# Gated MLP, delta-rule and memory-attention block with normalised output projection

A Trainium2 kernel in Tile, and a series of changes to it. Each change is traced through the code, then its result is given.

The kernel first projects a 256-row memory to keys and values in 16 k-steps, while the 2048-wide rows of x are normalised, transposed and split into F32R high and low parts. Each large product is three matmuls on such parts, accumulated in PSUM banks that `acc` and `dnr` divide between them, and the wide projections are built from seven block products with sums and differences. The delta-rule branch inverts its triangular matrices by blocks: `levels` merges 32-wide blocks into 64-wide and then 128-wide ones, handling even and odd matrices side by side in one tile. PE does the matmuls and transposes, the scalar and vector engines evacuate and scale, and DMAs go out on the sync, pool and scalar queues. A `Plan` object takes each instruction with a rank and an optional gate, and the framework adds the semaphores that follow from reads and writes of tiles.

## The inputs

The reference program's inputs, by name, type and shape:

~~~text
x: float32 [1, 1024, 2048]
mem: float32 [1, 256, 2048]
ln_g: float32 [1, 2048]
w_in: float32 [1, 2048, 6672]
gmlp_ln_g: float32 [1, 512]
gmlp_ln_b: float32 [1, 512]
gmlp_ws: float32 [1, 4, 128, 128]
gmlp_bs: float32 [1, 4, 128]
conv_w: float32 [1, 4, 3072]
dn_a_log: float32 [1, 8]
dn_dt_bias: float32 [1, 8]
dn_norm_g: float32 [1, 128]
mem_norm_g: float32 [1, 2048]
w_mem_kv: float32 [1, 2048, 1024]
w_out: float32 [1, 2048, 2048]
final_g: float32 [2048]
~~~

## The kernel

This version passes the check below. Parts that the changes do not touch are left out, as marked.

~~~python
import heapq
import math
from contextlib import ExitStack, contextmanager
import concourse.bass as bass
import concourse.tile as tile
from concourse import mybir
from concourse._compat import with_exitstack
F32 = mybir.dt.float32
F32R = mybir.dt.float32r
AF = mybir.ActivationFunctionType
ALU = mybir.AluOpType
AX = mybir.AxisListType
PSUM = bass.MemoryType.PSUM
DRAM = bass.MemoryType.DRAM
P = 128
D = 2048
KT = D // P
NQ = 4
SEQ = 1024
HT = 512
NT = HT // P
NMEM = 256
GW, DW, XW = 512, 1024, 512
NG, NH, NX = 4, 8, 4
EPS = 1e-6
C_U, C_V, C_Z = 0, GW, 2 * GW
C_Q = 3 * GW
C_K = C_Q + DW
C_DV = C_K + DW
C_DZ = C_DV + DW
C_AB = C_DZ + DW
C_CQ = C_AB + 2 * NH
C_CZ = C_CQ + XW
KP = 4
NEG = -1.0e30
# ... lines 36 to 39 left out
    def __init__(self, plan, eng, ns):
        self.plan, self.eng, self.ns = plan, eng, ns
    def __getattr__(self, name):
        fn = getattr(self.ns, name)
        return lambda *a, **k: self.plan.add(self.eng, name, fn, a, k)
class Plan:
    SEEN = {"pe": 55.0, "act": 35.0, "dve": 35.0, "pool": 78.0, "sp": 60.0}
    SLACK = 600.0
    OVERLAP = {"pe": 0.0, "act": 90.0, "dve": 80.0, "pool": 50.0, "sp": 0.0}
    PACKET = (8.5, 0.0368)
    QUEUES = 16
    DMA_FIXED = 2900.0
    SWITCH = 250.0
    TABLES = {AF.Exp: "exp", AF.Silu: "silu", AF.Gelu_apprx_tanh: "gelu"}
    TABLE_LOAD = 1500.0
    STAY = 1.5
    URGENT, LATE = 2.0, 1000.0
# ... lines 57 to 71 left out
    def rank(self, cls):
        old, self.cls = self.cls, cls
        yield
        self.cls = old
    @contextmanager
    def behind(self, op):
        old, self.gate = self.gate, op
        yield
        self.gate = old
    @contextmanager
    def together(self):
        self.bundle = []
        yield
        self.bundle = None
# ... lines 86 to 294 left out
):
# ... lines 296 to 298 left out
    sb = ctx.enter_context(tc.tile_pool(name="sb", bufs=1))
    ps = ctx.enter_context(tc.tile_pool(name="ps", bufs=1, space=PSUM))
    dr = ctx.enter_context(tc.tile_pool(name="dr", bufs=1, space=DRAM))
    R = Plan(nc)
    V, S, G, PE, Q = R.dve, R.act, R.pool, R.pe, R.sp
    rank, behind = R.rank, R.behind
    def C(shape, name, dt=F32):
        return sb.tile(list(shape), dt, name=name, tag=name)[:]
    def DT(shape, name, dt=F32):
        return dr.tile(list(shape), dt, name=name, tag=name)[:]
    class Ring:
        def __init__(self, tag, n, shape, pool=sb, dt=F32):
            self.bufs = [pool.tile(list(shape), dt, name=f"{tag}{i}", tag=f"{tag}{i}")[:] for i in range(n)]
            if pool is sb:
                R.users.update({b.tensor.name: [] for b in self.bufs})
            self.i = 0
        def __call__(self):
            self.i += 1
            return self.bufs[(self.i - 1) % len(self.bufs)]
    class Slots:
        def __init__(self, tag, n, shape):
            self.tag, self.turn, self.shape, self.i, self.made = tag, range(n), list(shape), 0, [None] * n
        def __call__(self, dt=F32, slot=None):
            k = self.turn[self.i % len(self.turn)] if slot is None else slot
            t = sb.tile(self.shape, dt, name=f"{self.tag}_{self.i}", tag=f"{self.tag}s{k}")[:]
# ... lines 324 to 328 left out
    def heir(old, name, tag, n=4 * HT, dt=F32):
        t = sb.tile([P, n], dt, name=name, tag=tag)[:]
        R.users[t.tensor.name] = []
        R.heir[t.tensor.name] = old.tensor.name
        return t
    def bc(ap, n):
        return ap.unsqueeze(ap.ndim).to_broadcast(list(ap.shape) + [n])
    def rep(ap, n):
        return ap.unsqueeze(1).to_broadcast([ap.shape[0], n, ap.shape[1]])
    def tok(ap):
        return ap.rearrange("p (t c) -> p t c", c=P)
    ahq = [C([P, NT, 4, P], f"ahi{q}", F32R) for q in range(NQ)]
    alq = [C([P, NT, 4, P], f"alo{q}", F32R) for q in range(NQ)]
    for t in (*ahq, *alq):
        R.users[t.tensor.name] = []
    ahi = [ahq[k // 4][:, :, k % 4] for k in range(KT)]
    alo = [alq[k // 4][:, :, k % 4] for k in range(KT)]
    wraw = Ring("wraw", 2, [P, 2 * HT])
    whi = Ring("whi", 2, [P, 2 * HT], dt=F32R)
    wlo = Ring("wlo", 2, [P, 2 * HT], dt=F32R)
    kvraw = [*wraw.bufs]
    kvhi, kvlo = [*whi.bufs], [*wlo.bufs]
    et = [C([P, HT], f"et{i}") for i in range(2)]
    ring = {t: Slots(t, 2, [P, HT]) for t in ("kT", "qT", "vs", "kd", "ai")}
    twin = {t: C([P, 2 * HT], f"{t}w") for t in ring}
    whole_of = {t.tensor.name: t for t in twin.values()}
    ring |= {t: Slots(t, 2, [P, 2 * HT]) for t in ("inv", "gt")}
    ring["ut"] = Ring("ut", 2, [P, 2 * HT])
    ring["E"] = Ring("E", 2, [P, HT])
    ring["tn"] = Ring("tn", 4, [P, HT])
    ring["xr"] = Ring("xr", 3, [P, HT + 3])
    ring["hs"] = Ring("hs", 4, [P, 10, NT])
    jk = C([P, 2 * HT], "jk", mybir.dt.bfloat16)
    small = Ring("small", 8, [P, 8])
    acc = [ps.tile([P, HT], F32, name=f"acc{i}", tag=f"acc{i}")[:] for i in range(4)]
    dnr = Ring("dn", 4, [P, HT], pool=ps)
    turn = {"dn": 0}
    h0_d = DT([KT // 2, P, 2 * HT], "h0d")
    hT_d = DT([NH // 2, P, 2 * HT], "hTd")
    ident, ones, utri = (C([P, P], n) for n in ("ident", "ones", "utri"))
    G.memset(ones, 1.0)
    G.memset(ident, 0.0)
# ... lines 371 to 374 left out
    def rsqrt_to(o, a):
        with rank(1):
            G.tensor_tensor(out=o, in0=a, in1=mhalf[:, : a.shape[1]], op=ALU.pow)
    def split_to(hi, lo, src, eng):
        S.copy(hi, src)
        eng.tensor_tensor(out=lo, in0=src, in1=hi, op=ALU.subtract)
    def mm(a, lhs, rhs, start, stop, cls=9):
        with rank(cls):
            return PE.matmul(a, lhs, rhs, start=start, stop=stop, skip_group_check=True)
    def triple(a, l, r, start, stop, cls=9):
        mm(a, l[0], r[0], start, False, cls)
        mm(a, l[0], r[1], False, False, cls)
        return mm(a, l[1], r[0], False, stop, cls)
    def ahl(k):
        return ahi[k], alo[k]
    def joined(ts):
        out, i = [], 0
        while i < len(ts):
            w = whole_of.get(ts[i].tensor.name)
            out.append(ts[i] if w is None else w)
            i += 1 if w is None else 2
        return out
    def row_scale(xq):
        s = small()
        parts = joined(xq)
        for c, t in enumerate(parts):
            S.activation(jk[:, 0 : t.shape[1]], t, AF.Square, accum_out=s[:, c : c + 1])
        V.tensor_reduce(s[:, 4:5], s[:, 0 : len(parts)], axis=AX.X, op=ALU.add)
        V.tensor_scalar(s[:, 4:5], s[:, 4:5], 1.0 / D, EPS, op0=ALU.mult, op1=ALU.add)
        rsqrt_to(s[:, 5:6], s[:, 4:5])
        return s[:, 5:6]
    def halves(t):
        n = t.shape[1] // 2
        return [t[:, i * n : (i + 1) * n] for i in range(2)]
    def row_tiles(tag):
        return [ring[tag](), ring[tag](), *halves(twin[tag])]
    def rows_of(d, q, tt):
        return d[2 * q : 2 * q + 2, :, tt * 2 * P : (tt + 1) * 2 * P].rearrange("j p n -> p j n")
    def twos_of(t):
        return t.rearrange("p (j n) -> p j n", j=2)
    R.late = R.LATE
    kvraw += [ring["ut"]() for _ in range(2)]
    mem_rows = [row_tiles("kT"), row_tiles("qT")]
    x_rows = {}
    whole_of.update((t.tensor.name, t) for t in ring["ut"].bufs)
    def load_mem(q):
        for mt in range(2):
            Q.dma_start(mem_rows[mt][q], mem[mt * P : (mt + 1) * P, q * HT : (q + 1) * HT])
    def kv_parts(k):
        n = XW if k == 0 else 2 * XW
        return [slice(i, i + n) for i in range(0, 2 * XW, n)]
    def load_kv(k):
        for i, sl in enumerate(kv_parts(k)[::-1]):
            (S if (k, i) == (0, 0) else Q).dma_start(kvraw[k % 4][:, sl], w_mem_kv[k * P : (k + 1) * P, sl])
    def load_x(tt, tag, after=(None,) * 4):
        x_rows[tt] = row_tiles(tag)
        for c in range(4):
            with behind(after[c] or R.gate), rank(2.8):
                Q.dma_start(x_rows[tt][c], x[tt * P : (tt + 1) * P, c * HT : (c + 1) * HT])
    y1 = C([P, 2 * NT, 32], "y1")
    rows = y1.rearrange("p c m -> p (c m)")[:, 0:P]
    mrow = rows[0:16]
    with rank(2):
# ... lines 438 to 444 left out
    with rank(3):
        load_mem(2)
        load_mem(3)
    va, ka = dnr.bufs[0:2], acc
    flip = dnr.bufs[2:4]
    def spare():
        turn["dn"] = 1 - turn["dn"]
        return flip[turn["dn"]]
    def warm(n):
        t = spare()
        for _ in range(n):
            PE.matmul(t[:, 0:P], ones, ones, start=True, stop=True)
    turn["dn"] = 1
    warm(7)
    pt = acc[3]
    PE.transpose(pt[:, 0:32], rows[0:32], ident[0:32, 0:32])
    gcol = C([P, 32], "gcol")
    with rank(1):
        V.tensor_copy(gcol, pt[:, 0:32])
    def times_g(o, tp, q):
        V.tensor_tensor(out=o, in0=tp, in1=bc(gcol[:, 16 + 4 * q : 20 + 4 * q], P), op=ALU.mult)
    def spread_mem(q):
        h, l = (ring[t](F32R).rearrange("p (k n) -> p k n", k=4) for t in ("gt", "inv"))
        for mt in range(2):
            tp = spare()
            for k in range(4):
                PE.transpose(tp[:, k * P : (k + 1) * P], mem_rows[mt][q][:, k * P : (k + 1) * P], ident)
            sl = slice(mt * P, (mt + 1) * P)
            with rank(2):
                split_to(h[:, :, sl], l[:, :, sl], tok(tp), V)
        return h, l
    def prep(tt, put, bank, order=range(NQ)):
        xq = x_rows[tt]
        r = row_scale(xq)
        for q in order:
            if H0 <= tt < NT:
                V.tensor_scalar(xq[q], xq[q], r, None, op0=ALU.mult)
            else:
                S.activation(xq[q], xq[q], AF.Copy, scale=r)
            tp = bank()
            for k in range(4):
                PE.transpose(tp[:, k * P : (k + 1) * P], xq[q][:, k * P : (k + 1) * P], ident)
            put(q, tok(tp))
    H0 = NT // 2
    def first_ab(tt):
        return ka[tt][:, NMEM : NMEM + P]
    def decay_rows(a, q, t, start):
        with R.together():
            for j in range(4):
                k = 4 * q + j
                PE.matmul(a[j * 32 : (j + 1) * 32], abw[:, k * 16 : k * 16 + 32], t[:, j],
                          start=start, stop=q == NQ - 1, skip_group_check=True)
    def put0(tt):
        def put(q, tp):
            t = tok(ring["tn"]())
            with rank(1):
                times_g(t, tp, q)
            with rank(2):
                split_to(ahq[q][:, tt], alq[q][:, tt], t, V)
            if tt < H0:
                decay_rows(first_ab(tt), q, t, False)
            with rank(5):
                Q.dma_start(rows_of(h0_d, q, tt), twos_of(t.rearrange("p k c -> p (k c)")))
        return put
    rm = []
    kvmark = []
    abw = C([P, HT], "abw")
    G.memset(abw[:, KT * 16 : KT * 16 + 16], 0.0)
    mhl = [spread_mem(0)]
    warm(2)
    for k in range(KT):
        mh, ml = mhl[k // 4]
        if k >= 4:
            with rank(3):
                load_kv(k)
        hi, lo = kvhi[k % 2], kvlo[k % 2]
        with rank(2):
            for sl in kv_parts(k)[::-1]:
                raw = kvraw[k % 4][:, sl]
                if k == 0:
                    V.tensor_scalar(hi[:, sl], raw, gcol[:, k : k + 1], None, op0=ALU.mult)
                else:
                    S.activation(hi[:, sl], raw, AF.Copy, scale=gcol[:, k : k + 1])
                V.scalar_tensor_tensor(lo[:, sl], raw, gcol[:, k : k + 1], hi[:, sl], op0=ALU.mult, op1=ALU.subtract)
        kk = k % 4
        for mt in range(2):
            sl = slice(mt * P, (mt + 1) * P)
            triple(va[mt], (mh[:, kk, sl], ml[:, kk, sl]), (hi[:, XW:], lo[:, XW:]), k == 0, k == KT - 1)
        for h in range(NX):
            sl = slice(h * P, (h + 1) * P)
            triple(ka[h][:, :NMEM], (hi[:, sl], lo[:, sl]), (mh[:, kk], ml[:, kk]), k == 0, False)
        kvmark.append(R.ops[-1])
        if k == 0:
            with behind(kvmark[-1]), rank(2):
                G.dma_start(abw[:, 0 : KT * 16].rearrange("p (k c) -> p k c", c=16),
                            w_in[:, C_AB : C_AB + 16].rearrange("(k p) c -> p k c", p=P))
        if k in (1, 4, 8):
            with behind(kvmark[-1]):
                mhl.append(spread_mem(len(mhl)))
        if k == 1:
            load_x(0, "vs", kvmark[1:2] * 4)
        if k == 3:
            for mt in range(2):
                rm.append(C([P, 1], f"rm{mt}"))
                V.tensor_copy(rm[mt], row_scale(mem_rows[mt]))
        if k == 4:
            load_x(1, "kd", kvmark[4:5] * 4)
        if k == 5:
            prep(0, put0(0), spare)
        if k == 7:
            dg, rmb = (ring["E"]()[:, 0:NMEM] for _ in range(2))
            for mt in range(2):
                V.tensor_scalar(dg[:, mt * P : (mt + 1) * P], ident, rm[mt], None, op0=ALU.mult)
            pt = spare()
            PE.matmul(pt[:, 0:NMEM], ones, dg, start=True, stop=True)
            S.copy(rmb, pt[:, 0:NMEM])
        if k == 9:
            prep(1, put0(1), spare)
            load_x(2, "kT", (kvmark[6], kvmark[7], kvmark[7], kvmark[8]))
        if k == 13:
            load_x(3, "qT", (kvmark[10], kvmark[11], kvmark[11], kvmark[12]))
            with rank(2):
                prep(2, put0(2), spare, (2, 3, 0, 1))
    kv_d = DT([2, NX, P, NMEM], "kvd")
    with rank(1):
        kfs = [t[:, i * NMEM : (i + 1) * NMEM] for t in et for i in range(2)]
        for h in range(NX):
            V.tensor_tensor(out=kfs[h], in0=ka[h][:, :NMEM], in1=rmb, op=ALU.mult)
    for h in range(NX):
        with rank(2.5):
            G.dma_start(kv_d[0, h], kfs[h])
    for mt in range(2):
        t = ring[("ai", "kd")[mt]]()
        with rank(1):
            S.activation(t, va[mt], AF.Copy, scale=rm[mt])
        with rank(2.5):
            G.dma_start(kv_d[1, :, :, mt * P : (mt + 1) * P].rearrange("h p e -> p h e"), tok(t))
    with rank(2):
        prep(3, put0(3), spare, (2, 3, 0, 1))
    sums0 = ring["xr"].bufs[1][:, 0:HT]
    with rank(2):
        for tt in range(H0):
            S.copy(sums0[:, tt * P : (tt + 1) * P], first_ab(tt))
    R.gate = kvmark[8]
    with rank(2.5):
        for at, n, src in ((0, 96, conv_w.rearrange("k (c p) -> (k c) p", p=P)),
                           (96, 4, gmlp_ln_g[0].rearrange("(c p) -> c p", p=P)),
                           (100, 4, gmlp_ln_b[0].rearrange("(c p) -> c p", p=P)), (104, 1, dn_norm_g)):
            G.dma_start(rows[at : at + n], src)
        dtb = C([P, NH], "dtb")
        G.dma_start(dtb, dn_dt_bias[0].partition_broadcast(P))
        nal = C([P, NH], "nal")
        G.dma_start(nal, dn_a_log[0].partition_broadcast(P))
    R.gate = kvmark[-1]
    G.affine_select(out=utri, in_=ones, compare_op=ALU.is_ge, fill=0.0, base=0,
                    pattern=[[1, P]], channel_multiplier=-1)
    with rank(3.5):
        S.activation(nal, nal, AF.Exp)
        V.tensor_scalar(nal, nal, -1.0, None, op0=ALU.mult)
        pt = dnr.bufs[3]
        PE.transpose(pt[:, 0:105], rows[0:105], ident[0:105, 0:105])
        cw = C([P, 96], "cw")
        col2 = C([P, 9], "col2")
# ... lines 608 to 614 left out
    NJ = NH // 2
# ... lines 616 to 628 left out
    def over(bufs):
        r = Ring("", 0, None)
        r.bufs = bufs
        return r
    def blk(w, k, c0):
        return w[k * P : (k + 2) * P, c0 : c0 + HT].rearrange("(u p) c -> p u c", u=2)
    def left_sums(tt, q):
        a = room()
        c, d = x_rows[NT + tt][q], x_rows[NT + tt][q + 2]
        V.tensor_tensor(out=tok(a), in0=ahq[q][:, tt], in1=alq[q][:, tt], op=ALU.add)
        V.tensor_tensor(out=d, in0=c, in1=d, op=ALU.add)
        V.tensor_tensor(out=c, in0=a, in1=c, op=ALU.subtract)
        V.tensor_tensor(out=a, in0=d, in1=a, op=ALU.subtract)
        for i, t in ((1, a), (0, d), (2, c)):
            Q.dma_start(rows_of(s_all[i], q, tt), twos_of(t))
    def prep1(i):
        def put(q, tp):
            t = x_rows[NT + i][q]
            times_g(tok(t), tp, q)
            if q >= NQ // 2:
                Q.dma_start(rows_of(hT_d, q - NQ // 2, i), twos_of(t))
        prep(NT + i, put, work)
    def silu(a):
        with rank(1):
            S.activation(a, a, AF.Silu)
    def gelu(a, o):
        with rank(1):
            S.activation(o, a, AF.Gelu_apprx_tanh)
    abt = C([P, NT, 2 * NH], "abt")
    gr = C([NT * NH, P], "gr")
    y2 = C([P, 2 * NT, 64], "y2")
    steps = C([P, HT], "steps")
    spares = over([states[:, 0:HT], states[:, HT:], steps] + [t.rearrange("p c m -> p (c m)") for t in (y2, tblk)])
    r3, ww = ([steps[:, i * P : (i + 1) * P] for i in two] for two in ((0, 1), (2, 3)))
    scs = [C([P, 7, NT, NH], f"sc{hf}") for hf in range(2)]
    sct = C([P, 5, NT, NH], "sct")
    gcs = [DT([NH, HT], f"gcd{hf}") for hf in range(2)]
    scan_banks, work = dnr.bufs[0:2], over(dnr.bufs[2:4])
    def decay_split():
        a = work()[:, 0 : H0 * P]
        with R.together():
            for i, part in enumerate((ahi, alo)):
                for q in range(NQ):
                    for j in range(4):
                        k = 4 * q + j
                        PE.matmul(a[j * 32 : (j + 1) * 32], abw[:, k * 16 : k * 16 + 32],
                                  part[k][:, H0:].bitcast(F32), start=i == q == 0, stop=i == 1 and q == NQ - 1)
        S.copy(sums0[:, H0 * P :], a)
    def decays(hf, a, bank):
        NU, M = NT * NH, P
        ab = a
        sc = scs[hf]
        beta, gg, gc, egl, edk, ngb, w0 = (sc[:, i] for i in range(7))
        w1, w2, w3, w4, egc = (sct[:, i] for i in range(5))
        tp = bank()
        for tt in range(NT):
            PE.transpose(tp[:, tt * M : tt * M + M], ab[:, tt * P : (tt + 1) * P], ident[0:M, 0:M])
        with rank(R.cls):
            V.tensor_reduce(abt, tp[:, 0 : NT * M].rearrange("p (t g c) -> p t c g", t=NT, c=4 * NH)[:, :, 0 : 2 * NH], axis=AX.X, op=ALU.add)
            S.activation(beta, abt[:, :, NH:], AF.Tanh, scale=0.5)
            V.tensor_scalar(beta, beta, 1.0, 0.5, op0=ALU.add, op1=ALU.mult)
            V.tensor_tensor(out=w0, in0=abt[:, :, 0:NH], in1=rep(dtb, NT), op=ALU.add)
            S.activation(w1, w0, AF.Abs)
            S.activation(w1, w1, AF.Exp, scale=-1.0)
            V.tensor_scalar(w2, w1, 2.0, None, op0=ALU.add)
            V.reciprocal(w2, w2)
            V.tensor_tensor(out=w2, in0=w1, in1=w2, op=ALU.mult)
            V.tensor_tensor(out=w3, in0=w2, in1=w2, op=ALU.mult)
            V.tensor_scalar(w4, w3, 1.0 / 15.0, None, op0=ALU.mult)
            for c in (13.0, 11.0, 9.0, 7.0, 5.0, 3.0):
                V.scalar_tensor_tensor(w4, w4, 1.0 / c, w3, op0=ALU.add, op1=ALU.mult)
            V.scalar_tensor_tensor(w4, w4, 1.0, w2, op0=ALU.add, op1=ALU.mult)
            V.tensor_scalar(w0, w0, 0.0, None, op0=ALU.max)
            V.scalar_tensor_tensor(w0, w4, 2.0, w0, op0=ALU.mult, op1=ALU.add)
            V.tensor_tensor(out=gg, in0=w0, in1=rep(nal, NT), op=ALU.mult)
            dp = bank()
            ggf = gg.rearrange("p t h -> p (t h)")
            PE.matmul(dp[:, 0:NU], utri, ggf, start=True, stop=True)
            PE.matmul(dp[:, NU : 2 * NU], ones, ggf, start=True, stop=True)
            gcf = gc.rearrange("p t h -> p (t h)")
            V.tensor_copy(gcf, dp[:, 0:NU])
            S.activation(egl.rearrange("p t h -> p (t h)"), dp[:, NU : 2 * NU], AF.Exp)
            V.tensor_tensor(out=edk.rearrange("p t h -> p (t h)"), in0=dp[:, NU : 2 * NU], in1=gcf,
                            op=ALU.subtract)
            S.activation(edk, edk, AF.Exp)
            S.activation(egc, gc, AF.Exp)
            V.tensor_scalar(ngb, egc, -1.0, None, op0=ALU.mult)
            V.tensor_scalar(w0, gc, -1.0, None, op0=ALU.mult)
            tp = bank()
            byh = sct[:, 0].rearrange("p t h -> p (t h)")
            V.tensor_copy(byh.rearrange("p (h t) -> p t h", t=NT), dp[:, 0:NU].rearrange("p (t h) -> p t h", h=NH))
            PE.transpose(tp[0:NU, 0:P], byh, ident)
            V.tensor_copy(gr, tp[0:NU, 0:P])
            Q.dma_start(gcs[hf].rearrange("h (t p) -> (h t) p", p=P), gr)
    todo = []
    begun = {}
    def to_tokens(*pairs):
        with R.together():
            for src, tp in pairs:
                for tt in range(NT):
                    PE.transpose(tp[:, tt * P : (tt + 1) * P], src[:, tt * P : (tt + 1) * P], ident)
        return [tok(tp) for src, tp in pairs]
    def conv(which, h, hf, o):
# ... lines 732 to 745 left out
        V.scalar_tensor_tensor(o, t, 1.0, o, op0=ALU.add, op1=ALU.mult)
    def by_token(o, src, scale):
        for tt in range(NT):
            S.activation(o[:, tt], src[:, tt], AF.Copy, scale=scale[:, tt : tt + 1])
    def sumsq(o, src):
        for tt in range(NT):
            S.activation(jk[:, 0:P], src[:, tt], AF.Square, accum_out=o[:, tt : tt + 1])
# ... lines 753 to 793 left out
    def block_home(p, hf):
        return [DT([8, 32, 32], f"gdr{hf}{p}_{b}") for b in range(4)]
    def blocks_out(gt, gdr, i):
        for b in range(4):
            sl = slice(b * 32, (b + 1) * 32)
            with rank(1):
                G.dma_start(gdr[b][NT * i : NT * i + NT].rearrange("c j i -> j c i"), gt[sl, :, sl])
    def flat(start, *aps):
        start(*(a.rearrange("p a b -> p (a b)") for a in aps))
# ... lines 803 to 827 left out
    def levels(gt, tdr, udr):
        NB = 2 * NT
        def twos(a):
            v = a.rearrange("p (q e) m -> p q e m", e=2)
            return v[:, :, 0], v[:, :, 1]
# ... lines 833 to 836 left out
        (ge, go), (te, to), (ue, uo) = twos(g), twos(t), twos(u)
        def blocks_in(dst, src, b, e=slice(0, NB)):
            G.dma_start(dst, src[b * NB : (b + 1) * NB][e].rearrange("c i j -> i c j"))
        even, odd = slice(0, NB, 2), slice(1, NB, 2)
        G.memset(ue[32:64, :, 64:96], 0.0)
        with rank(1):
            blocks_in(t[0:32, :, 0:32], tdr, 0)
            with behind(R.ops[-1]):
                G.dma_start(ge[64:P, :, 0:64], go[0:64, :, 64:P])
            blocks_in(to[64:96, :, 0:32], tdr, 2, even)
            blocks_in(to[64:96, :, 32:64], tdr, 2, odd)
            for b in range(4):
                sl = slice(b * 32, (b + 1) * 32)
                blocks_in(u[sl, :, sl], udr, b)
            blocks_in(te[32:64, :, 32:64], tdr, 1, even)
            blocks_in(te[64:96, :, 0:32], tdr, 0, odd)
            blocks_in(te[96:P, :, 32:64], tdr, 1, odd)
            blocks_in(ue[0:32, :, 64:96], udr, 2, odd)
            blocks_in(ue[32:64, :, 96:P], udr, 3, odd)
        d = work()
        d32 = d[:, 0 : NB * 32].rearrange("p (c m) -> p c m", m=32)
        with R.together():
            for c in range(NB):
                for b in (0, 64):
                    tc = to[64:96, c // 2, c % 2 * 32 : c % 2 * 32 + 32] if b else t[0:32, c, 0:32]
                    PE.matmul(d32[b + 32 : b + 64, c], g[b : b + 32, c, b + 32 : b + 64], tc, start=True, stop=True)
        for b in (0, 64):
            with rank(1):
                S.copy(y1[b + 32 : b + 64], d32[b + 32 : b + 64])
        with rank(1):
            V.memset(ge[0:64, :, 0:64], 0.0)
            V.memset(ge[64:P, :, 64:P], 0.0)
        du = work()
        d32 = du[:, 0 : NB * 32].rearrange("p (c m) -> p c m", m=32)
        de, do = twos(d32)
        with R.together():
            for c in range(NB):
                for b in (0, 64):
                    PE.matmul(d32[b : b + 32, c], y1[b + 32 : b + 64, c], u[b + 32 : b + 64, c, b + 32 : b + 64],
                              start=True, stop=True)
                b = c % 2 * 64 + 32
                PE.matmul(d32[b : b + 32, c], u[32:64, c, 32:64], y1[32:64, c], start=True, stop=True)
        with rank(1):
            S.copy(te[32:64, :, 0:32], de[32:64])
        with rank(1):
            S.copy(te[96:P, :, 0:32], do[96:P])
        with rank(1):
            S.copy(ue[0:32, :, 96:P], do[64:96])
        for b in (64, 0):
            with rank(1):
                S.copy(u[b : b + 32, :, b + 32 : b + 64], d32[b : b + 32])
        z = y2.rearrange("p (q e) m -> p q (e m)", e=2)
        d = work()[:, 0 : NB * 32].rearrange("p (q m) -> p q m", m=64)
        for q in range(NB // 2):
            PE.matmul(d[:, q], ge[:, q], te[:, q], start=True, stop=True)
        with rank(1):
            S.copy(z[64:P, :, 0:64], d[64:P])
        with rank(1):
            S.copy(z[0:64, :, 64:P], d[0:64])
        d = work()[:, 0 : NB * 32].rearrange("p (q m) -> p q m", m=64)
        for q in range(NB // 2):
            PE.matmul(d[:, q], z[:, q], ue[:, q, 64:P], start=True, stop=True)
        with rank(1):
            S.copy(ue[0:64, :, 64:P], d[0:64])
        with rank(1):
            S.copy(uo[0:64, :, 64:P], d[64:P])
        R.slow = R.land = 0.0
        return ut
    def scan_step(hf, hp, tt, qs, ks, rest, ut):
        egl, ngb = scs[hf][:, 3], scs[hf][:, 5]
        sl = slice(tt * P, (tt + 1) * P)
        heads = []
        for i, h in enumerate(hp):
            kd, ai, vs = (t[:, tt] for t in rest[i])
            d = [scan_banks[i][:, k * P : (k + 1) * P] for k in range(2)]
            heads.append((st[h], qs[i][:, sl], ks[i][:, sl], kd, ai, vs, ut[:, i, tt], *d, r3[i], ww[i],
                          egl[:, tt, h : h + 1], ngb[:, tt, h : h + 1]))
        first, last = hf == tt == 0, (hf, tt) == (1, NT - 1)
        with rank(1):
            if not first:
                with R.together():
                    for s, q, k, kd, ai, vs, u, d0, d1, r, w, e, n in heads:
                        PE.matmul(d0, k, s, start=True, stop=True)
                for s, q, k, kd, ai, vs, u, d0, d1, r, w, e, n in heads:
                    V.scalar_tensor_tensor(r, d0, n, vs, op0=ALU.mult, op1=ALU.add)
# ... lines 922 to 973 left out
    def front_late(p, hf, inv):
# ... lines 975 to 987 left out
        return hf, hp, gt.rearrange("p (h t i) -> p h t i", h=2, i=P), qs, ks, hss, rest, inv
    def values(hf, hp, gt, qs, ks, hss, rest, inv):
        for i, h in enumerate(hp):
            v = ring["tn"]()
            conv(2, h, hf, v)
            R.slow = 800.0
            by_token(rest[i][2], to_tokens((v, work()))[0], hss[i][:, 4])
            R.slow = 0.0
    def back(hf, hp, gt, qs, ks, hss, rest, inv, ut):
        for tt in range(NT):
            scan_step(hf, hp, tt, qs, ks, rest, ut)
        heads_out(hf, hp, hss, rest)
# ... lines 1000 to 1021 left out
    def first_block(i, b, j):
        k = slice((NH * i + j) * P, (NH * i + j + 1) * P)
        qk = w_in[k, C_Q : C_Q + 2 * DW].rearrange("p (s c) -> p s c", s=2)
        return [qk[:, :, 0 : 3 * P]] if b == 0 else [w_in[k, C_DV : C_DV + HT], qk[:, :, 3 * P : 4 * P]]
    def by_row(a, u):
        return [x_.rearrange("p (t u c) -> p u t c", u=2, c=P)[:, u] for x_ in a]
    def cuts(ts):
        return ts if len(ts) == 2 else (ts[0][:, 0:HT], ts[0][:, HT:W1])
    def raws_of(*ts):
        return over([[t[:, 0:W1]] for t in ts])
    def fetch(dst, blk_):
        if len(blk_) == 2:
            v, qk = cuts(dst)
            Q.dma_start(v, blk_[0])
            Q.dma_start(twos_of(qk), blk_[1])
        elif len(dst) == 1:
            Q.dma_start(twos_of(dst[0]), blk_[0])
        else:
            a, b = dst
            Q.dma_start(a[:, 0 : 3 * P], blk_[0][:, 0])
            Q.dma_start(a[:, 3 * P :], blk_[0][:, 1, 0:P])
            Q.dma_start(b, blk_[0][:, 1, P:])
    def split_first(ts):
        h, l = hi1(), lo1()
        with rank(2):
            if len(ts) == 1:
                split_to(h[:, 0:W1], l[:, 0:W1], ts[0], V)
            else:
                for d, e, t in zip(cuts([h]), cuts([l]), ts):
                    split_to(d, e, t, V)
        return h, l
    def fresh(i, b, j, cls=4):
        ts = raw1()
        with rank(cls), behind(R.gate or kvmark[11]):
            fetch(ts, first_block(i, b, j))
        return ts
    FIRST_BLOCK = {2: (1, 0), 1: (0, 0), 6: (1, 1), 7: (0, 0), 4: (1, 0), 5: (1, 1), 3: (1, 1)}
    def meet(m, ts, r):
        whole = len(ts) == len(r) == 1
        for t, x_ in zip(*((ts, r) if whole else (cuts(ts), cuts(r)))):
            minus(t if m in (0, 6) else x_, *((t, x_) if m == 7 else (x_, t)))
    def right_first(m, j):
        ts = kept1[j]
        if m == 1:
            with rank(3.3), behind(kvmark[11]):
                fetch(ts, first_block(0, 0, j))
            return split_first(ts)
        r = fresh(*FIRST_BLOCK[m], j, 2.9 if m == 2 else 4)
        if m in (2, 3):
            return split_first(r)
        meet(m, ts, r)
        return split_first(ts if m == 6 else r)
    def first_product(m, take):
        def left(j, u):
            if m in (1, 2):
                k = j + NH * (m == 2)
                return ahi[k], alo[k]
            if u == 0:
                lefts[:] = h_left(m, (j, j + 1))
            return by_row(lefts, u)
        def cell(t, j, w, a, ts=None):
            o = wide6[t]
            if ts:
                o, a = o[:, ts.start * P : ts.stop * P], [x_[:, ts] for x_ in a]
            triple(o, [x_[:, t * P : (t + 1) * P] for x_ in w], a,
                   j == 0 and m in (2, 1, 5) and not (ts and ts.start), j == NH - 1)
        lefts, begin = [], 0
# ... lines 1089 to 1110 left out
    ORDER, FIRST, SUM = (2, 1, 6, 5, 3, 7, 4), (1, 7, 2), {5: 0, 6: 1, 7: 2, 3: 3}
    def minus(o, a, b):
        with rank(2):
            V.tensor_tensor(out=o, in0=a, in1=b, op=ALU.subtract)
    def add(o, a, b, cls=1):
        with rank(cls):
            V.tensor_tensor(out=o, in0=a, in1=b, op=ALU.add)
    def keep(o, a):
        with rank(1):
            S.copy(o, a)
    def first_done(hf, b, t, y):
        which, h = divmod(t, 3) if b == 0 else (2, t) if t < NJ else (t - NJ, 3)
        with rank(2.4):
            Q.dma_start(p_d[which][h][:, hf * HT : (hf + 1) * HT], y)
# ... lines 1125 to 1127 left out
    inv1 = ring["inv"]()
    raw1 = raws_of(*kvraw[:2], wsbt)
    tiles = [halves(twin["kd"]) + halves(twin["vs"]), [h for t in ring["ut"].bufs for h in halves(t)],
             halves(ring["gt"]()) + halves(twin["ai"]), halves(twin["kT"]) + halves(twin["qT"])]
    with rank(3):
        for i in range(NT):
            x_rows[NT + i] = tiles[i]
            for c in range(4):
                with behind(kvmark[11 + i]):
                    Q.dma_start(tiles[i][c], x[(NT + i) * P : (NT + i + 1) * P, c * HT : (c + 1) * HT])
    strips = ring["xr"].bufs[2][:, 0:HT]
    room = over([*spares.bufs, *et])
    R.slow = 800.0
    with rank(4):
        for i in range(NT):
            prep1(i)
            a = work()[:, 0:P]
            for q in range(NQ):
                decay_rows(a, q, tok(x_rows[NT + i][q]), q == 0)
            S.copy(strips[:, i * P : (i + 1) * P], a)
            if i == 1:
                decay_split()
            with rank(4.2):
                for q in range(2):
                    left_sums(i, q)
    with rank(4.1):
        decays(1, strips, lambda: dnr.bufs[3])
        decays(0, sums0, lambda: dnr.bufs[2])
    R.slow = 0.0
    c11 = []
    first_product(2, lambda t, a: c11.append((t, a)))
    ywide = [heir(ahq[2], "y0", "ahi2"), heir(alq[3], "y1w", "alo3"), heir(ahq[3], "y2w", "ahi3")]
    yu, yz, obs = ([t[:, k * HT : (k + 1) * HT] for k in range(4)] for t in ywide)
# ... lines 1161 to 1163 left out
    def c11_done(t, a):
        add(yu6[t], a, yu6[t])
        first_done(0, 0, t, yu6[t])
    kept, vs01 = [[twin[t]] for t in ("kT", "qT", "kd", "ai")], halves(twin["vs"])
    alq2 = heir(alq[2], "y3", "alo2")
    more = halves(alq2)
# ... lines 1170 to 1187 left out
    def load2(ts, src):
# ... lines 1189 to 1194 left out
        return ts
    def split2(srcs, hi, lo):
        with rank(2):
            for i, t in enumerate(srcs):
# ... lines 1199 to 1201 left out
    ends = {}
    def seven(left, right, banks, takes, order, rows=False, last=False):
        for n, key in enumerate(order):
            c, m = divmod(key, 10)
# ... lines 1206 to 1232 left out
    def loaded(src):
        with rank(4):
            raw = load2(araw(), src)
        return split2(raw, ah4(), al4())
# ... lines 1237 to 1251 left out
    def m_left(m, js):
        if m in SUM:
            return loaded([s_d[j][SUM[m]] for j in js])
        return loaded([mix_d[m == 4][(set1 if m == 1 else set2)[j]] for j in js])
    def plain(srcs):
        with rank(4):
            return load2([wraw2()], srcs)[0]
    def split_r(srcs):
        return split2(srcs, whi3(), wlo3())
    AT = {1: (0, 0), 2: (1, 0), 3: (1, 1), 4: (1, 0), 6: (1, 1), 7: (0, 0)}
    def rights_back(blocks):
        def get(m, js):
            ts = kept[js[0] // 2]
            if m == 6:
                return split_r(ts)
            if m == 7:
                with rank(4), behind(chunk_ends[-8]):
                    load2(ts, blocks(0, 1, js))
            r = plain(blocks(*((1, 1) if m in (7, 5) else AT[m]), js))
            parts = [(ts[0], r)]
            if m == 7:
                for t, x_ in parts:
                    minus(t, x_, t)
                return split_r(ts)
            if m == 4:
                with rank(4), behind(chunk_ends[-4]):
                    q = load2(side(), blocks(0, 0, js))
                for b, t, x_ in zip(q, halves(ts[0]), halves(r)):
                    add(t, t, b, 2)
                    minus(x_, x_, t)
            if m == 5:
                for t, x_ in parts:
                    minus(x_, x_, t)
            return split_r([r])
        return get
    def rights_made(blocks):
        def get(m, js):
            n = js[0] // 2
            ts = kept[n]
            if m == 1:
                with rank(4), behind(chunk_ends[-8]):
                    load2(ts, blocks(0, 1, js))
            if m == 5:
                return split_r(ts)
            r = plain(blocks(*AT[m], js))
            parts = [(ts[0], r)]
            if m < 4:
                w = split_r([r])
                if m in (1, 3):
                    for t, x_ in parts:
                        minus(t, *((t, x_) if m == 1 else (x_, t)))
                return w
            for t, x_ in parts:
                minus(x_, *((t, x_) if m == 7 else (x_, t)))
            return split_r([r])
# ... lines 1307 to 1325 left out
        def w_block(i, b, js):
            return blk(w_in, NH * i + js[0], pairs[c][b])
        seven(h_left, [rights_made(w_block)], lambda m: wide, takes, ORDER)
    def to_conv(which):
        def done(hf, t, y):
            Q.dma_start(p_d[which][NJ + t][:, hf * HT : (hf + 1) * HT], y)
        return done
    def blocks(c, *dones, dest=None):
        project_pair(c, lambda hf, b, t, y: dones[b](hf, t, y), dest)
# ... lines 1335 to 1348 left out
    def c21_done(t, a):
        o = ob1()
        keep(o, a)
        first_done(1, 0, t, o)
    def closing(hf, b, y):
        def done(t, a):
            add(y[t], a, y[t])
            first_done(hf, b, t, y[t])
        return done
# ... lines 1358 to 1419 left out
    def gate(hf, t, y):
        silu(y)
        Q.dma_start(g_d[hf][t], y)
# ... lines 1423 to 1473 left out
    def gmlp_gate(hf, g, y):
        silu(y)
        both(0, g, hf, g, y)
# ... lines 1477 to 1531 left out
    def attn_gate(hf, h, y):
        silu(y)
        both(1, NG + h, hf, h, y)
# ... lines 1535 to 1537 left out
    fg = [t[:, i * HT : (i + 1) * HT] for t in fg for i in range(2)]
    ssy = [[small() for _ in range(NT)] for _ in range(2)]
    ys = [[[None] * 4 for _ in range(NT)] for _ in range(2)]
    def close(half_, t):
        r, r0 = ssy[half_][t], half_ * HT + t * P
        V.scalar_tensor_tensor(r[:, 4:5], r[:, 3:4], 1.0 / D, r[:, 4:5], op0=ALU.mult, op1=ALU.add)
        rsqrt_to(r[:, 5:6], r[:, 4:5])
        for c in (3, 0, 1, 2):
            y = ys[half_][t][c]
            to = Q
            if c == 3:
                V.scalar_tensor_tensor(y, y, r[:, 5:6], fg[c], op0=ALU.mult, op1=ALU.mult)
            elif c == 2:
                V.tensor_scalar(y, y, r[:, 5:6], None, op0=ALU.mult)
            else:
                S.activation(y, y, AF.Copy, scale=r[:, 5:6])
                if half_ == 0 and t >= 2:
                    to = S
            to.dma_start(out[r0 : r0 + P, c * HT : (c + 1) * HT], y)
    def square(half_, t, c):
        S.activation(jk[:, 0:HT], ys[half_][t][c], AF.Square, accum_out=ssy[half_][t][:, c : c + 1])
    w4 = [[b[:, i * HT : (i + 1) * HT] for k in range(2) for b in [ring[tag](slot=k)] for i in range(2)]
          for tag in ("inv", "gt")]
    cq4 = [[ring[tag]() for tag in tags for k in range(2)] for tags in (("kT", "qT"), ("vs", "kd"))]
    out_set = [
        {(0, 0): [ring["ai"]() for k in range(2)] + vs01, (1, 1): yu, (1, 0): yz, (0, 1): obs},
        {(0, 0): cq4[0], (1, 1): w4[1], (1, 0): w4[0], (0, 1): cq4[1]},
    ]
    for cp, tiles in enumerate(out_set):
        for (hf, b), ts in tiles.items():
            for t in range(NT):
                ys[hf][t][2 * cp + b] = ts[t]
    def load_x(cp, key, t, m):
        (hf, b), r0 = key, key[0] * HT + t * P
        with rank(5), behind(ends[m, t]):
            Q.dma_start(out_set[cp][key][t], x[r0 : r0 + P, (2 * cp + b) * HT : (2 * cp + b + 1) * HT])
    for t in range(NT):
# ... lines 1575 to 1615 left out
        def w_block(i, b, js):
            return blk(w_out, (set1, set2)[i][js[0]], (c1 + b) * HT)
# ... lines 1618 to 1624 left out
_INS = ['x', 'mem', 'ln_g', 'w_in', 'gmlp_ln_g', 'gmlp_ln_b', 'gmlp_ws', 'gmlp_bs', 'conv_w', 'dn_a_log',
        'dn_dt_bias', 'dn_norm_g', 'mem_norm_g', 'w_mem_kv', 'w_out', 'final_g']
_OUTS = [((1, 1024, 2048), 'float32')]
def kernel(**inputs):
# ... lines 1629 to 1635 left out
    for name in _INS:
        a = _np.ascontiguousarray(inputs[name])
        arrays[f"in_{name}_dram"] = a
        args.append(nc.dram_tensor(f"in_{name}_dram", a.shape, _mybir.dt.from_np(a.dtype), kind="ExternalInput").ap())
    for i, (shape, dtype) in enumerate(_OUTS):
        dt = _mybir.dt.from_np(_np.dtype(dtype))
        args.append(nc.dram_tensor(f"out_{i}_dram", shape, dt, kind="ExternalOutput").ap())
# ... lines 1643 to 1648 left out
~~~

## The check

Each version is built for the chip and then run in the instruction-level simulator with its race detector on. The run must end, and the outputs must be finite and agree with the reference within bounds. A version can fail by a data race (a PSUM bank conflict among them), a semaphore race, a deadlock, NaN or inf, wrong values, a read of memory that it has not written, or a refusal by the build. The simulator fills memory that was never written with NaN and refuses most reads of bytes that still belong to an earlier tile. Tile gives a tile its slot at its first write; tiles of one tag take their slots in the order in which the code first writes them, while other ready work may be reordered; a deadlock over slots is found when the kernel is built.

## Change 1, to the kernel above

~~~diff
--- before.py
+++ after.py
@@ -416,7 +416,6 @@
     kvraw += [ring["ut"]() for _ in range(2)]
     mem_rows = [row_tiles("kT"), row_tiles("qT")]
     x_rows = {}
-    whole_of.update((t.tensor.name, t) for t in ring["ut"].bufs)
     def load_mem(q):
         for mt in range(2):
             Q.dma_start(mem_rows[mt][q], mem[mt * P : (mt + 1) * P, q * HT : (q + 1) * HT])
~~~

The change drops the line that registers the two ring["ut"] buffers in whole_of, so joined no longer merges their halves into whole tiles. Two things are to be checked: whether row_scale, given four ut halves, writes every column of s that its tensor_reduce reads without touching s[:, 4:5], and whether no other use of whole_of needs the ut entries.

`row_scale` runs one `S.activation` per entry of `parts`, each with `accum_out=s[:, c : c + 1]`, and then reduces `s[:, 0 : len(parts)]`. The row `[h for t in ring["ut"].bufs for h in halves(t)]` has four tiles of 512 columns. With no `ut` name in `whole_of`, `w` is None each time, `i` advances by 1, and `parts` has four entries. The squares fill columns 0 to 3 of the 8-column `small()` buffer. The reduce reads 0:4 and writes `s[:, 4:5]`, which no accumulation touches. The squares cover 4 × 512 = 2048 = `D` elements, the same ones that two parts of 1024 cover, and each uses 512 of the 1024 columns of `jk`.

The printed read of the dictionary is `w = whole_of.get(ts[i].tensor.name)` in `joined`, whose printed caller is `row_scale`. The twin entries come from the dictionary's definition and stay, so a `row_tiles` row still gives three parts. `kvraw` holds the `ut` tiles themselves and `load_kv` writes them without a lookup. Only the grouping of one sum changes.

Verdict: it passes the check.

Result: the version passed the check.

## Change 2, to the kernel above

~~~diff
--- before.py
+++ after.py
@@ -863,9 +863,6 @@
         for b in (0, 64):
             with rank(1):
                 S.copy(y1[b + 32 : b + 64], d32[b + 32 : b + 64])
-        with rank(1):
-            V.memset(ge[0:64, :, 0:64], 0.0)
-            V.memset(ge[64:P, :, 64:P], 0.0)
         du = work()
         d32 = du[:, 0 : NB * 32].rearrange("p (c m) -> p c m", m=32)
         de, do = twos(d32)
@@ -894,8 +891,10 @@
         with rank(1):
             S.copy(z[0:64, :, 64:P], d[0:64])
         d = work()[:, 0 : NB * 32].rearrange("p (q m) -> p q m", m=64)
-        for q in range(NB // 2):
-            PE.matmul(d[:, q], z[:, q], ue[:, q, 64:P], start=True, stop=True)
+        with R.together():
+            for q in range(NB // 2):
+                PE.matmul(d[0:64, q], z[64:P, q, 0:64], ue[64:P, q, 64:P], start=True, stop=True)
+                PE.matmul(d[64:P, q], z[0:64, q, 64:P], ue[0:64, q, 64:P], start=True, stop=True)
         with rank(1):
             S.copy(ue[0:64, :, 64:P], d[0:64])
         with rank(1):
~~~

The change removes the two memsets on ge in levels and splits the last product, z by ue, into two half-partition matmuls per q. Two things are to be checked: whether the unsplit product of ge[:, q] and te[:, q] receives only the terms it should from ge's diagonal blocks, and whether the split matmuls cover every nonzero block of z[:, q].

`PE.matmul(d[:, q], ge[:, q], te[:, q], start=True, stop=True)` sums over all 128 partitions. Partitions 0:64 of `te` hold the even matrix and 64:128 the odd one, filled by `blocks_in` and by the copies out of `de` and `do`. The wanted terms are `ge[0:64, q, 64:P]` by the even half and `ge[64:P, q, 0:64]`, fetched from `go[0:64, :, 64:P]`, by the odd half.

The diagonal blocks hold data too. The first-level matmuls read `g[b : b + 32, c, b + 32 : b + 64]` for `b` 0 and 64 and all eight `c`, which for even `c` lies inside `ge[0:64, :, 0:64]` and `ge[64:P, :, 64:P]`. The removed memsets cleared exactly these blocks. Now `d[0:64, q]` adds `ge[0:64, q, 0:64]` by the even half to the odd result, and `d[64:P, q]` adds the mirror term to the even one.

The split matmuls read `z[64:P, q, 0:64]` and `z[0:64, q, 64:P]`, the two blocks that the copies write, so coverage is complete. Their contents are already contaminated, and the wrong blocks enter `ue` and `uo`, hence the `ut` that `scan_step` uses.

Verdict: it gives wrong values.

Result: the version gave wrong values.

~~~text
output 0 (1, 1024, 2048): relative error 2.293e-01 (under 2e-2 is asked for); farthest at (0, 866, 1301): -1.856382966041565 for 0.2525371015071869
~~~

## Change 3, to the kernel above

~~~diff
--- before.py
+++ after.py
@@ -887,15 +887,19 @@
                 S.copy(u[b : b + 32, :, b + 32 : b + 64], d32[b : b + 32])
         z = y2.rearrange("p (q e) m -> p q (e m)", e=2)
         d = work()[:, 0 : NB * 32].rearrange("p (q m) -> p q m", m=64)
-        for q in range(NB // 2):
-            PE.matmul(d[:, q], ge[:, q], te[:, q], start=True, stop=True)
+        with R.together():
+            for q in range(NB // 2):
+                PE.matmul(d[64:P, q], ge[0:64, q, 64:P], te[0:64, q], start=True, stop=True)
+                PE.matmul(d[0:64, q], ge[64:P, q, 0:64], te[64:P, q], start=True, stop=True)
         with rank(1):
             S.copy(z[64:P, :, 0:64], d[64:P])
         with rank(1):
             S.copy(z[0:64, :, 64:P], d[0:64])
         d = work()[:, 0 : NB * 32].rearrange("p (q m) -> p q m", m=64)
-        for q in range(NB // 2):
-            PE.matmul(d[:, q], z[:, q], ue[:, q, 64:P], start=True, stop=True)
+        with R.together():
+            for q in range(NB // 2):
+                PE.matmul(d[0:64, q], z[64:P, q, 0:64], ue[64:P, q, 64:P], start=True, stop=True)
+                PE.matmul(d[64:P, q], z[0:64, q, 64:P], ue[0:64, q, 64:P], start=True, stop=True)
         with rank(1):
             S.copy(ue[0:64, :, 64:P], d[0:64])
         with rank(1):
~~~

The change splits the last two products of levels, ge by te and z by ue, into two half-partition matmuls per q, bundled by R.together(). Two things are to be checked: whether the blocks of ge and z left out contribute nothing to the full products, and whether the two start=True matmuls of each q leave each other's half of d intact.

The two `V.memset` lines zero `ge[0:64, :, 0:64]` and `ge[64:P, :, 64:P]` before the product, so the half-sums left out for `ge` are zero times `te`. For `z`, the copies place the even result in `z[64:P, :, 0:64]` and the odd one in `z[0:64, :, 64:P]`. `ue[64:P, q, 64:P]` is the even matrix's block, and `ue[0:64, q, 64:P]` is the odd matrix's, loaded by `blocks_in(ue[0:32, :, 64:96], udr, 2, odd)` and its companions. The split pairs even with even and odd with odd, as the copies into `ue` and `uo` require. A diagonal block of `z` would only mix the two matrices.

Each split matmul carries both `start=True` and `stop=True`. The Trainium skill's page "PSUM — Partial Sum Buffer" limits the clearing to the bank's written 32-partition quadrants, and to bits, not data. Outputs at 0:64 touch quadrants 0 and 1, those at 64:P quadrants 2 and 3. Successive `q` use separate 64-column pieces, 256 of 512 columns in all. Within each product, one half of the contraction rows always feeds one quadrant pair, so both halves of `d` survive.

Verdict: it passes the check.

Result: the version passed the check.

## Change 4, on top of change 3

~~~diff
--- before.py
+++ after.py
@@ -863,9 +863,6 @@
         for b in (0, 64):
             with rank(1):
                 S.copy(y1[b + 32 : b + 64], d32[b + 32 : b + 64])
-        with rank(1):
-            V.memset(ge[0:64, :, 0:64], 0.0)
-            V.memset(ge[64:P, :, 64:P], 0.0)
         du = work()
         d32 = du[:, 0 : NB * 32].rearrange("p (c m) -> p c m", m=32)
         de, do = twos(d32)
~~~

The change removes the two memsets that zero ge[0:64, :, 0:64] and ge[64:P, :, 64:P] in levels. Two things are to be checked: whether no later instruction reads those diagonal blocks of ge expecting zeros, and whether ge[0:64, q, 64:P] and ge[64:P, q, 0:64], which the split matmuls read, hold their final values without the memsets.

After the removed lines, `levels` uses `ge` in one place, the bundled pair of matmuls with stationary operands `ge[0:64, q, 64:P]` and `ge[64:P, q, 0:64]`. Both are off-diagonal 64-wide blocks. The first-level product does read the diagonal blocks, as `g[b : b + 32, c, b + 32 : b + 64]`, but it stands ahead of the memsets and wants the data, not zeros. The later matmuls take `z`, `ue`, `y1` and `u`. `levels` returns `ut`, and `values` and `back` accept `gt` without using it. Nothing there expects the zeros.

The memsets covered partitions 0:64 with columns 0:64, and partitions 64:128 with columns 64:128. The matmuls read partitions 0:64 with columns 64:128, and partitions 64:128 with columns 0:64, so the overlap is zero elements. The first operand arrives with `gt`. The second is written by `G.dma_start(ge[64:P, :, 0:64], go[0:64, :, 64:P])`, and that write followed by the matmul's read is a tracked dependency that does not pass through a memset. Both operands keep their final values.

Verdict: it passes the check.

Result: the version passed the check.

## Change 5, on top of change 3

~~~diff
--- before.py
+++ after.py
@@ -896,10 +896,8 @@
         with rank(1):
             S.copy(z[0:64, :, 64:P], d[0:64])
         d = work()[:, 0 : NB * 32].rearrange("p (q m) -> p q m", m=64)
-        with R.together():
-            for q in range(NB // 2):
-                PE.matmul(d[0:64, q], z[64:P, q, 0:64], ue[64:P, q, 64:P], start=True, stop=True)
-                PE.matmul(d[64:P, q], z[0:64, q, 64:P], ue[0:64, q, 64:P], start=True, stop=True)
+        for q in range(NB // 2):
+            PE.matmul(d[:, q], z[:, q], ue[:, q, 64:P], start=True, stop=True)
         with rank(1):
             S.copy(ue[0:64, :, 64:P], d[0:64])
         with rank(1):
~~~

The change turns the last product of levels back into one full matmul of z[:, q] and ue[:, q, 64:P] per q, keeping the ge product split. Two things are to be checked: whether z[0:64, :, 0:64] and z[64:P, :, 64:P] hold zeros when read, and whether the split ge product fills both halves of d before the copies into z.

The restored `PE.matmul(d[:, q], z[:, q], ue[:, q, 64:P], start=True, stop=True)` sums over 128 partitions. `ue[0:64, q, 64:P]` holds the odd matrix's block and `ue[64:P, q, 64:P]` the even one's, both nonzero, so nonzero diagonal blocks of `z` would mix the matrices. The kernel printed at the top, stated to pass, forms this identical product from the same `y2`, which requires those blocks to be zero there. What differs from that kernel is the split `ge` product. Its outputs are pieces of the PSUM view `d`, never of `y2`, and the two copies still write only `z[64:P, :, 0:64]` and `z[0:64, :, 64:P]`. The zeros are still present at the read.

The split `ge` product writes `d[64:P, q]` and `d[0:64, q]` for `q` 0 to 3, that is all 128 partitions of four 64-column pieces. The memsets make the omitted half-sums zero, so the values equal the full product's. Each matmul is a complete sum, and the two outputs lie in different quadrant pairs. `S.copy(z[64:P, :, 0:64], d[64:P])` and its partner read those bytes and therefore follow the matmuls. Both halves of `d` are filled.

Verdict: it passes the check.

Result: the version passed the check.

## Change 6, to the kernel above

~~~diff
--- before.py
+++ after.py
@@ -424,8 +424,8 @@
         n = XW if k == 0 else 2 * XW
         return [slice(i, i + n) for i in range(0, 2 * XW, n)]
     def load_kv(k):
-        for i, sl in enumerate(kv_parts(k)[::-1]):
-            (S if (k, i) == (0, 0) else Q).dma_start(kvraw[k % 4][:, sl], w_mem_kv[k * P : (k + 1) * P, sl])
+        for sl in kv_parts(k):
+            Q.dma_start(kvraw[k % 4][:, sl], w_mem_kv[k * P : (k + 1) * P, sl])
     def load_x(tt, tag, after=(None,) * 4):
         x_rows[tt] = row_tiles(tag)
         for c in range(4):
@@ -456,7 +456,7 @@
             PE.matmul(t[:, 0:P], ones, ones, start=True, stop=True)
     turn["dn"] = 1
     warm(7)
-    pt = acc[3]
+    pt = spare()
     PE.transpose(pt[:, 0:32], rows[0:32], ident[0:32, 0:32])
     gcol = C([P, 32], "gcol")
     with rank(1):
@@ -519,7 +519,7 @@
                 load_kv(k)
         hi, lo = kvhi[k % 2], kvlo[k % 2]
         with rank(2):
-            for sl in kv_parts(k)[::-1]:
+            for sl in kv_parts(k):
                 raw = kvraw[k % 4][:, sl]
                 if k == 0:
                     V.tensor_scalar(hi[:, sl], raw, gcol[:, k : k + 1], None, op0=ALU.mult)
@@ -527,6 +527,9 @@
                     S.activation(hi[:, sl], raw, AF.Copy, scale=gcol[:, k : k + 1])
                 V.scalar_tensor_tensor(lo[:, sl], raw, gcol[:, k : k + 1], hi[:, sl], op0=ALU.mult, op1=ALU.subtract)
         kk = k % 4
+        for h in range(NX):
+            sl = slice(h * P, (h + 1) * P)
+            triple(ka[h][:, :NMEM], (hi[:, sl], lo[:, sl]), (mh[:, kk], ml[:, kk]), k == 0, False)
         for mt in range(2):
             sl = slice(mt * P, (mt + 1) * P)
             triple(va[mt], (mh[:, kk, sl], ml[:, kk, sl]), (hi[:, XW:], lo[:, XW:]), k == 0, k == KT - 1)
~~~

The change issues the kv loads on Q in forward slice order, moves the gcol transpose to a spare() bank, and inserts a ka loop before the va loop. Two things are to be checked: whether ka[h][:, :NMEM] accumulates each k's triple exactly once, and whether pt from spare() is copied into gcol before spread_mem reuses its bank.

The diff adds a `for h in range(NX)` loop ahead of the `va` loop and deletes nothing behind it, so the kernel's own `ka` loop after `va` still stands. For each of the 16 values of `k`, `triple(ka[h][:, :NMEM], ...)` runs twice with the same `hi`, `lo`, `mh` and `ml`.

By the Trainium skill's page "PSUM — Partial Sum Buffer", a starting matmul overwrites, and one without the flag adds where the bit is set. At `k == 0` the second pass starts again and replaces the first, so that term counts once. For `k` 1 to 15 no `ka` matmul starts, and each term counts twice: `ka[h]` holds T0 + 2(T1 + ... + T15). `kfs[h]` multiplies by `rmb`, one factor per memory row, which cannot undo weights of 1 and 2. `kv_d[0, h]` receives wrong keys, while `va` is summed once.

With `turn["dn"] = 1`, `warm(7)` takes `flip[0]` and `pt` takes `flip[1]`. `spread_mem(0)` reaches `flip[1]` at `mt` 1, and its transposes wait for the `gcol` copy that reads `pt`. That place holds, but the keys are wrong.

Verdict: it gives wrong values.

Result: the version gave wrong values.

~~~text
output 0 (1, 1024, 2048): relative error 3.130e-01 (under 2e-2 is asked for); farthest at (0, 413, 205): 2.4336462020874023 for -0.764831006526947
~~~

## Change 7, on top of change 1

This one passes the check and is taken as given; later changes start from it.

~~~diff
--- before.py
+++ after.py
@@ -351,14 +351,13 @@
     et = [C([P, HT], f"et{i}") for i in range(2)]
     ring = {t: Slots(t, 2, [P, HT]) for t in ("kT", "qT", "vs", "kd", "ai")}
     twin = {t: C([P, 2 * HT], f"{t}w") for t in ring}
-    whole_of = {t.tensor.name: t for t in twin.values()}
     ring |= {t: Slots(t, 2, [P, 2 * HT]) for t in ("inv", "gt")}
     ring["ut"] = Ring("ut", 2, [P, 2 * HT])
     ring["E"] = Ring("E", 2, [P, HT])
     ring["tn"] = Ring("tn", 4, [P, HT])
     ring["xr"] = Ring("xr", 3, [P, HT + 3])
     ring["hs"] = Ring("hs", 4, [P, 10, NT])
-    jk = C([P, 2 * HT], "jk", mybir.dt.bfloat16)
+    jk = C([P, HT], "jk", mybir.dt.bfloat16)
     small = Ring("small", 8, [P, 8])
     acc = [ps.tile([P, HT], F32, name=f"acc{i}", tag=f"acc{i}")[:] for i in range(4)]
     dnr = Ring("dn", 4, [P, HT], pool=ps)
@@ -387,19 +386,11 @@
         return mm(a, l[1], r[0], False, stop, cls)
     def ahl(k):
         return ahi[k], alo[k]
-    def joined(ts):
-        out, i = [], 0
-        while i < len(ts):
-            w = whole_of.get(ts[i].tensor.name)
-            out.append(ts[i] if w is None else w)
-            i += 1 if w is None else 2
-        return out
     def row_scale(xq):
         s = small()
-        parts = joined(xq)
-        for c, t in enumerate(parts):
-            S.activation(jk[:, 0 : t.shape[1]], t, AF.Square, accum_out=s[:, c : c + 1])
-        V.tensor_reduce(s[:, 4:5], s[:, 0 : len(parts)], axis=AX.X, op=ALU.add)
+        for c in range(4):
+            S.activation(jk, xq[c], AF.Square, accum_out=s[:, c : c + 1])
+        V.tensor_reduce(s[:, 4:5], s[:, 0:4], axis=AX.X, op=ALU.add)
         V.tensor_scalar(s[:, 4:5], s[:, 4:5], 1.0 / D, EPS, op0=ALU.mult, op1=ALU.add)
         rsqrt_to(s[:, 5:6], s[:, 4:5])
         return s[:, 5:6]
@@ -423,8 +414,8 @@
         n = XW if k == 0 else 2 * XW
         return [slice(i, i + n) for i in range(0, 2 * XW, n)]
     def load_kv(k):
-        for i, sl in enumerate(kv_parts(k)[::-1]):
-            (S if (k, i) == (0, 0) else Q).dma_start(kvraw[k % 4][:, sl], w_mem_kv[k * P : (k + 1) * P, sl])
+        for sl in kv_parts(k):
+            Q.dma_start(kvraw[k % 4][:, sl], w_mem_kv[k * P : (k + 1) * P, sl])
     def load_x(tt, tag, after=(None,) * 4):
         x_rows[tt] = row_tiles(tag)
         for c in range(4):
@@ -455,7 +446,7 @@
             PE.matmul(t[:, 0:P], ones, ones, start=True, stop=True)
     turn["dn"] = 1
     warm(7)
-    pt = acc[3]
+    pt = spare()
     PE.transpose(pt[:, 0:32], rows[0:32], ident[0:32, 0:32])
     gcol = C([P, 32], "gcol")
     with rank(1):
@@ -476,10 +467,7 @@
         xq = x_rows[tt]
         r = row_scale(xq)
         for q in order:
-            if H0 <= tt < NT:
-                V.tensor_scalar(xq[q], xq[q], r, None, op0=ALU.mult)
-            else:
-                S.activation(xq[q], xq[q], AF.Copy, scale=r)
+            S.activation(xq[q], xq[q], AF.Copy, scale=r)
             tp = bank()
             for k in range(4):
                 PE.transpose(tp[:, k * P : (k + 1) * P], xq[q][:, k * P : (k + 1) * P], ident)
@@ -518,7 +506,7 @@
                 load_kv(k)
         hi, lo = kvhi[k % 2], kvlo[k % 2]
         with rank(2):
-            for sl in kv_parts(k)[::-1]:
+            for sl in kv_parts(k):
                 raw = kvraw[k % 4][:, sl]
                 if k == 0:
                     V.tensor_scalar(hi[:, sl], raw, gcol[:, k : k + 1], None, op0=ALU.mult)
@@ -526,12 +514,12 @@
                     S.activation(hi[:, sl], raw, AF.Copy, scale=gcol[:, k : k + 1])
                 V.scalar_tensor_tensor(lo[:, sl], raw, gcol[:, k : k + 1], hi[:, sl], op0=ALU.mult, op1=ALU.subtract)
         kk = k % 4
+        for h in range(NX):
+            sl = slice(h * P, (h + 1) * P)
+            triple(ka[h][:, :NMEM], (hi[:, sl], lo[:, sl]), (mh[:, kk], ml[:, kk]), k == 0, False)
         for mt in range(2):
             sl = slice(mt * P, (mt + 1) * P)
             triple(va[mt], (mh[:, kk, sl], ml[:, kk, sl]), (hi[:, XW:], lo[:, XW:]), k == 0, k == KT - 1)
-        for h in range(NX):
-            sl = slice(h * P, (h + 1) * P)
-            triple(ka[h][:, :NMEM], (hi[:, sl], lo[:, sl]), (mh[:, kk], ml[:, kk]), k == 0, False)
         kvmark.append(R.ops[-1])
         if k == 0:
             with behind(kvmark[-1]), rank(2):
@@ -1062,7 +1050,7 @@
     def right_first(m, j):
         ts = kept1[j]
         if m == 1:
-            with rank(3.3), behind(kvmark[11]):
+            with rank(3.3):
                 fetch(ts, first_block(0, 0, j))
             return split_first(ts)
         r = fresh(*FIRST_BLOCK[m], j, 2.9 if m == 2 else 4)
@@ -1554,7 +1542,7 @@
                     to = S
             to.dma_start(out[r0 : r0 + P, c * HT : (c + 1) * HT], y)
     def square(half_, t, c):
-        S.activation(jk[:, 0:HT], ys[half_][t][c], AF.Square, accum_out=ssy[half_][t][:, c : c + 1])
+        S.activation(jk, ys[half_][t][c], AF.Square, accum_out=ssy[half_][t][:, c : c + 1])
     w4 = [[b[:, i * HT : (i + 1) * HT] for k in range(2) for b in [ring[tag](slot=k)] for i in range(2)]
           for tag in ("inv", "gt")]
     cq4 = [[ring[tag]() for tag in tags for k in range(2)] for tags in (("kT", "qT"), ("vs", "kd"))]
~~~

## Change 8, on top of change 7

~~~diff
--- before.py
+++ after.py
@@ -551,7 +551,7 @@
         if k == 13:
             load_x(3, "qT", (kvmark[10], kvmark[11], kvmark[11], kvmark[12]))
             with rank(2):
-                prep(2, put0(2), spare, (2, 3, 0, 1))
+                prep(2, put0(2), spare)
     kv_d = DT([2, NX, P, NMEM], "kvd")
     with rank(1):
         kfs = [t[:, i * NMEM : (i + 1) * NMEM] for t in et for i in range(2)]
@@ -567,7 +567,7 @@
         with rank(2.5):
             G.dma_start(kv_d[1, :, :, mt * P : (mt + 1) * P].rearrange("h p e -> p h e"), tok(t))
     with rank(2):
-        prep(3, put0(3), spare, (2, 3, 0, 1))
+        prep(3, put0(3), spare)
     sums0 = ring["xr"].bufs[1][:, 0:HT]
     with rank(2):
         for tt in range(H0):
~~~

The change lets prep(2) and prep(3) process their quarters in the default order instead of (2, 3, 0, 1). Two things are to be checked: whether each x_rows quarter is loaded before prep reads it without a cyclic wait on the kT and qT slots, and whether spare() banks and ring["tn"] buffers are reused only after their last reader.

`prep` calls `row_scale(xq)` before its quarter loop, and that squares `xq[0]` to `xq[3]`. Every scaling takes `r`, so all four loads precede the first quarter whatever the order. The loads stay in `c` order 0 to 3, behind `kvmark[6]` to `kvmark[8]` for tile 2 and `kvmark[10]` to `kvmark[12]` for tile 3, all recorded before the `load_x` calls. Tile 2 takes over the `kT` storage of `mem_rows[0]`, tile 3 the `qT` storage of `mem_rows[1]`. Their readers are `spread_mem`, issued before the loop and at `k` 1, 4 and 8, and `row_scale` at `k == 3`. These come before `k` 9 and 13 and need nothing from `prep(2)` or `prep(3)`, so no circle closes.

`spare()` alternates two banks whatever `q` is, and `times_g` reads each `tp` before the bank's next transposes may write. `ring["tn"]` has four buffers for four quarters. A rewrite waits for the reads in `split_to`, `decay_rows` and the `h0_d` DMA. For tiles 2 and 3 `tt < H0` is false, so no PSUM sum depends on the order. Outputs go to `ahq[q]`, `alq[q]` and rows chosen by `q`, which are disjoint.

Verdict: it passes the check.

Result: the version passed the check.

## Change 9, on top of change 7

~~~diff
--- before.py
+++ after.py
@@ -520,6 +520,9 @@
         for mt in range(2):
             sl = slice(mt * P, (mt + 1) * P)
             triple(va[mt], (mh[:, kk, sl], ml[:, kk, sl]), (hi[:, XW:], lo[:, XW:]), k == 0, k == KT - 1)
+        for h in range(NX):
+            sl = slice(h * P, (h + 1) * P)
+            triple(ka[h][:, :NMEM], (hi[:, sl], lo[:, sl]), (mh[:, kk], ml[:, kk]), k == 0, False)
         kvmark.append(R.ops[-1])
         if k == 0:
             with behind(kvmark[-1]), rank(2):
@@ -551,7 +554,7 @@
         if k == 13:
             load_x(3, "qT", (kvmark[10], kvmark[11], kvmark[11], kvmark[12]))
             with rank(2):
-                prep(2, put0(2), spare, (2, 3, 0, 1))
+                prep(2, put0(2), spare)
     kv_d = DT([2, NX, P, NMEM], "kvd")
     with rank(1):
         kfs = [t[:, i * NMEM : (i + 1) * NMEM] for t in et for i in range(2)]
@@ -567,7 +570,7 @@
         with rank(2.5):
             G.dma_start(kv_d[1, :, :, mt * P : (mt + 1) * P].rearrange("h p e -> p h e"), tok(t))
     with rank(2):
-        prep(3, put0(3), spare, (2, 3, 0, 1))
+        prep(3, put0(3), spare)
     sums0 = ring["xr"].bufs[1][:, 0:HT]
     with rank(2):
         for tt in range(H0):
~~~

The change adds a ka loop after the va loop, beside the one already before it, and uses the default quarter order in prep(2) and prep(3). Two things are to be checked: whether ka[h][:, :NMEM] accumulates each k's triple exactly once, and whether prep in the new order reads each x_rows quarter only after its load.

The version it starts from already runs the `ka` loop ahead of the `va` loop in each of the 16 k-steps. The diff adds a second `for h in range(NX)` loop behind `va`, with the same operands, the same output `ka[h][:, :NMEM]` and the same flags `k == 0, False`.

At `k == 0` the added loop's first matmul per `h` starts again. The Trainium skill's page "PSUM — Partial Sum Buffer" says such a matmul clears the bits and overwrites, so the first copy of that term is discarded. From `k` 1 to 15 no `ka` matmul starts, the bits are set, and both loops add. Each bank ends with one T0 and two each of T1 to T15. `V.tensor_tensor(out=kfs[h], in0=ka[h][:, :NMEM], in1=rmb, op=ALU.mult)` scales whole columns and cannot restore equal weights. The keys sent to `kv_d[0, h]` are wrong.

The quarter order is harmless. `row_scale(xq)` reads all four quarters of `x_rows[tt]` before `r` exists, and each scaling needs `r`, so every load precedes quarter 0. Tiles 2 and 3 make no `decay_rows` call. The doubled `ka` terms alone spoil the attention.

Verdict: it gives wrong values.

Result: the version gave wrong values.

~~~text
output 0 (1, 1024, 2048): relative error 3.130e-01 (under 2e-2 is asked for); farthest at (0, 413, 205): 2.433642625808716 for -0.764831006526947
~~~
